# A change to a kernel

A Trainium2 kernel in Tile. Each change is traced through the code before it is run; then its result is given, and at the end why.

## The inputs

From the reference program:

~~~python
D_MODEL = 1024
BATCH = 1
SEQ = 1024
DEPTH = 2
N_HEADS = 16
HEAD_DIM = D_MODEL // N_HEADS
HD = N_HEADS * HEAD_DIM
ROT_DIM = HEAD_DIM // 4
ROPE_THETA = 500000.0
Q_BLOCK = 128
N_KV_GROUPS = 2
HEADS_PER_GROUP = N_HEADS // N_KV_GROUPS
CMP_LEN = 32
CMP_STRIDE = 16
CMP_HIDDEN = 256
SLC_LEN = 64
SLC_TOPK = 16
WIN = 512
D_FF = 2816
CONV_W = 3
N_A_LAYERS = (DEPTH + 1) // 2
N_B_LAYERS = DEPTH // 2
RMS_EPS = 1e-6
NEG = -1e30
FORCED_SCORE = 1e6
FORGET_BIAS = 3.0
kernel_name = "yoco_fox_nsa_convffn"
_drawn_inputs = setup_inputs
def setup_inputs(seed: int = 0) -> dict:
    key = jax.random.key(seed)
    ks = jax.random.split(key, 32)
    f32 = jnp.float32
    nrm = lambda k, shape, s: jax.random.normal(k, shape, f32) * s
    gain = lambda k, shape: 1.0 + 0.02 * jax.random.normal(k, shape, f32)
    D, F, G = D_MODEL, D_FF, N_KV_GROUPS
    return {
        "x": jax.random.normal(ks[0], (BATCH, SEQ, D), f32),
        "positions": jnp.broadcast_to(jnp.arange(SEQ, dtype=jnp.int32), (BATCH, SEQ)),
        "a_norm": gain(ks[1], (N_A_LAYERS, D)),
        "a_w_in": nrm(ks[2], (N_A_LAYERS, D, 3 * HD + N_HEADS), D ** -0.5),
        "a_b_f": FORGET_BIAS + 0.1 * jax.random.normal(ks[3], (N_A_LAYERS, N_HEADS), f32),
        "a_q_gain": gain(ks[4], (N_A_LAYERS, HEAD_DIM)),
        "a_k_gain": gain(ks[5], (N_A_LAYERS, HEAD_DIM)),
        "a_w_out": nrm(ks[6], (N_A_LAYERS, HD, D), HD ** -0.5),
        "kv_norm": gain(ks[7], (D,)),
        "kv_w": nrm(ks[8], (D, 6 * G * HEAD_DIM), D ** -0.5),
        "kc_pe": nrm(ks[9], (CMP_LEN, HEAD_DIM), 0.02),
        "vc_pe": nrm(ks[10], (CMP_LEN, HEAD_DIM), 0.02),
        "kc_w1": nrm(ks[11], (CMP_LEN * HEAD_DIM, CMP_HIDDEN), (CMP_LEN * HEAD_DIM) ** -0.5),
        "kc_w2": nrm(ks[12], (CMP_HIDDEN, HEAD_DIM), CMP_HIDDEN ** -0.5),
        "vc_w1": nrm(ks[13], (CMP_LEN * HEAD_DIM, CMP_HIDDEN), (CMP_LEN * HEAD_DIM) ** -0.5),
        "vc_w2": nrm(ks[14], (CMP_HIDDEN, HEAD_DIM), CMP_HIDDEN ** -0.5),
        "kc_gain": gain(ks[15], (HEAD_DIM,)),
        "ks_gain": gain(ks[16], (HEAD_DIM,)),
        "kw_gain": gain(ks[17], (HEAD_DIM,)),
        "b_norm": gain(ks[18], (N_B_LAYERS, D)),
        "b_w_in": nrm(ks[19], (N_B_LAYERS, D, HD + 3 * N_HEADS), D ** -0.5),
        "b_b_gate": nrm(ks[20], (N_B_LAYERS, 3 * N_HEADS), 0.01),
        "b_q_gain": gain(ks[21], (N_B_LAYERS, HEAD_DIM)),
        "b_w_out": nrm(ks[22], (N_B_LAYERS, HD, D), HD ** -0.5),
        "f_norm": gain(ks[23], (DEPTH, D)),
        "f_w_up": nrm(ks[24], (DEPTH, D, 2 * F), D ** -0.5),
        "f_conv_w": nrm(ks[25], (DEPTH, CONV_W, 2 * F), CONV_W ** -0.5),
        "f_conv_b": nrm(ks[26], (DEPTH, 2 * F), 0.01),
        "f_w_down": nrm(ks[27], (DEPTH, F, D), F ** -0.5),
    }
def setup_inputs(seed=0):
    import zlib
    import numpy as np
    out = dict(_drawn_inputs(seed))
    spreads = {}
    factors = {'a_norm': 4.803,
     'a_q_gain': 8.0,
     'a_k_gain': 8.0,
     'kv_norm': 8.0,
     'kc_pe': 8.0,
     'vc_pe': 58.699,
     'kc_gain': 8.0,
     'ks_gain': 8.0,
     'kw_gain': 8.0,
     'b_norm': 8.0,
     'b_b_gate': 59.015,
     'b_q_gain': 8.0,
     'f_norm': 2.794,
     'f_conv_b': 5.599}
    for name, (base, spread) in spreads.items():
        noise = np.random.default_rng([zlib.crc32(name.encode()), seed]).standard_normal(out[name].shape)
        drawn = base * np.exp(spread * noise) if base else spread * noise
        out[name] = __import__('jax').numpy.asarray(drawn.astype(out[name].dtype))
    for name, factor in factors.items():
        out[name] = (out[name] * factor).astype(out[name].dtype)
    return out
~~~

## The kernel

This version passes the check below. Parts that the changes do not touch are left out, as marked.

~~~python
import math
from contextlib import ExitStack
import concourse.bass as bass
from concourse import mybir
FT = mybir.dt.float32
FR = mybir.dt.float32r
BF = mybir.dt.bfloat16
I32 = mybir.dt.int32
AF = mybir.ActivationFunctionType
OP = mybir.AluOpType
AX = mybir.AxisListType
PSUM = bass.MemoryType.PSUM
DRAM = bass.MemoryType.DRAM
P = 128
T = 1024
D = 1024
NT = T // P
ND = D // P
H = 16
HD = 64
G = 2
F = 2816
# ... lines 23 to 25 left out
NCMP = (T - 32) // 16 + 1
# ... lines 27 to 37 left out
REACH = {"PE": {"DVE": .2, "ACT": .2}, "ACT": {"PE": .27, "DVE": .14, "POOL": .16}, "DVE": {"PE": .26, "ACT": .13, "POOL": .18},
         "POOL": {"PE": .16, "DVE": .13, "ACT": .14}}
DMA = 2.2
PLAN = {
    "fox": dict(F=1e3, R=-1, M=.5, E=-1, N=1, K=-2, H=-.5, L=-1, V=2, G=-5, spread=.5, wo=3),
    "nsa": dict(F=1e3, R=-3, M=-.5, D=-5, K=.5, H=-2, L=.5, V=2, J=-1, G=2, spread=.5, wo=3, cmp=1),
}
class Buf:
# ... lines 46 to 54 stand in the diff
        self.ready, self.waits, self.then = 0.0, 0, []
# ... lines 56 to 63 stand in the diff
        return b
    def add(self, eng, dur, u, kind, fn, after=(), takes=(), uses=()):
        t = Task(eng, dur, u + self.plan.get(kind, 0), fn, takes, (*takes, *uses))
        for b in t.uses:
            b.left += 1
        for a in after:
            a.then.append(t)
            t.waits += 1
        self.tasks.append(t)
        return t
    def chain(self, u, steps, after=(), takes=(), uses=(), ready=0.0):
        for eng, dur, kind, fn in steps:
            t = self.add(eng, dur, u, kind, fn, after, takes, uses)
            t.ready, ready = ready, 0.0
            after, takes, uses = [t], (), (*takes, *uses)
        return t
    def start(self, t, free):
# ... lines 81 to 91 stand in the diff
        ready = {e: [t for t in self.tasks if t.eng == e and not t.waits] for e in free}
        for _ in self.tasks:
            best = None
            for e, l in ready.items():
                c = [(at, t) for t in l for at in [self.start(t, free[e])] if at is not None]
                if c:
                    first = min(at for at, _ in c)
                    at, _, t = min(((at, t.prio, t) for at, t in c if at <= first), key=lambda x: x[1])
                    if best is None or at < best[0]:
                        best = at, t
# ... lines 102 to 109 stand in the diff
            end += DMA if t.eng == "SP" else 0
            for b in t.uses:
                b.left -= 1
                b.free = max(b.free, end)
            for n in t.then:
                n.waits -= 1
                n.ready = max(n.ready, end + (REACH.get(t.eng, {}).get(n.eng, 0) if t.eng != n.eng else 0))
                if not n.waits:
                    ready[n.eng].append(n)
class Sum:
    def __init__(self, room):
        self.room, self.tasks, self.n = room, [], 0
    def rooms(self):
        return dict(uses=[self.room]) if self.tasks else dict(takes=[self.room])
# ... lines 124 to 126 left out
def f32(ap):
    return ap.bitcast(FT)
class Trunk:
    def __init__(self, tc, A):
        self.tc, self.nc, self.A = tc, tc.nc, A
    def pool(self, name, bufs=1, side=None, space=None):
        kw = {"space": space} if space is not None else {}
        if space is not DRAM:
            kw["reuse_waits"] = "tile"
        return self.tc.tile_pool(name=name, bufs=bufs, side=side, **kw)
    def mm3(self, out, a, b, start, stop):
        mm = self.nc.tensor.matmul
        mm(out, a[0], b[0], start=start, stop=False)
        mm(out, a[0], b[1], start=False, stop=False)
        mm(out, a[1], b[0], start=False, stop=stop)
    def split(self, src, hi, lo, lo_eng=None):
        nc = self.nc
        nc.scalar.copy(hi, src)
        (lo_eng or nc.vector).tensor_tensor(lo, src, f32(hi), op=OP.subtract)
    def pcopy(self, out, src):
        self.nc.gpsimd.tensor_scalar(out, src, 1.0, 0.0, op0=OP.mult, op1=OP.add)
# ... lines 148 to 162 left out
        nc, A = self.nc, self.A
# ... lines 164 to 196 left out
        ps = pp.tile([P, 512], FT, name="ps_t", tag="ps_t")
# ... lines 198 to 203 left out
        return [p.tile(shape, FR, name=f"{name}_{x}", tag=f"w{tag}_{x}") for x in "hl"]
    def wraw(self, shape):
        return self.wp.tile(shape, FT, name="w_raw", tag="w_raw")
    def wblock(self, lp, parts, engines=None):
# ... lines 208 to 233 left out
    def xk(self, xT, x, n, k, m=None):
        w = ND // len(xT[x][n])
        return xT[x][n][k // w][:, k % w if m is None else slice(k % w, k % w + m)]
    def xcol(self, xT, x, i, k, m=None):
        return self.xk(xT, x, i // 4, k, m)[..., i % 4 * P:(i % 4 + 1) * P]
    def norm_T(self, sp, ptile, src, i, xT, gain=None, tag="nt_xg", bufs=2, eng=None):
        self.norm_rows(sp.tile([P, D], FT, name="nt_xg", tag=tag, bufs=bufs), sp, src, gain, eng)(ptile, xT, i)
    def norm_rows(self, xg, sp, src, gain=None, eng=None):
        nc = self.nc
        eng = eng or nc.vector
        ss = sp.tile([P, 1], FT, name="nt_ss", bufs=2)
        nc.scalar.activation(xg, src, AF.Square, accum_out=ss)
        r = self.rstd(sp, ss, 1, 1.0 / D)
        if gain is not None:
            if eng is nc.vector:
                eng.scalar_tensor_tensor(xg, src, r, gain, op0=OP.mult, op1=OP.mult)
            else:
                eng.tensor_scalar(xg, src, r, 1.0, op0=OP.mult, op1=OP.mult)
                eng.tensor_tensor(xg, xg, gain, op=OP.mult)
        else:
            eng.tensor_scalar(xg, src, r, 1.0, op0=OP.mult, op1=OP.mult)
        return lambda ptile, xT, i: self.T_split(ptile, xg, xT, i)
# ... lines 256 to 264 left out
    def fox_in(self, xT, qT, kT, vS, extras):
        nc, A = self.nc, self.A
        w_in = A["a_w_in"][0]
        with self.pool("fi_s", 2) as sp, self.pool("fi_w", 3) as wp, \
# ... lines 269 to 275 left out
            ptile = lambda: pp.tile([P, 512], FT, name="ps_t", tag="ps_t")
# ... lines 277 to 290 left out
                    ps = pm.tile([P, 512], FT, name="ps_m")
# ... lines 292 to 326 left out
                ps = pp.tile([P, 4, P], FT, name="ps_t", tag="ps_t")
# ... lines 328 to 351 left out
            order = [0, 2, 1, 3, 4, 5]
# ... lines 353 to 365 left out
                    ps = pm.tile([P, 512], FT, name="ps_m")
# ... lines 367 to 374 left out
            for _ in beside:
                pass
# ... lines 377 to 379 left out
        ss = sp.tile([P, n], FT, name="hn_ss")
        nc.vector.tensor_reduce(ss, o, axis=AX.X, op=OP.add)
        r = self.rstd(sp, ss, n, 1.0 / HD)
        nc.vector.tensor_tensor(o, ps, r[:, :, None].to_broadcast([P, n, HD]), op=OP.mult)
# ... lines 384 to 398 stand in the diff
        sm = {}
        def scores():
            for m in ("nm", "ss", "rs"):
                sm[m] = self.ap_o.tile([P, 2], FT, name=m, bufs=8)
            masks = [m for z, (r, _) in enumerate(rows) for m in product(ps.t, z, r)]
            for out, mask, stop in masks:
                nc.tensor.matmul(out, self.identb, mask, start=False, stop=stop)
        a = F.add("PE", cols / 2400, u, "R", scores, after=load, takes=[ps], uses=uses)
        if joint:
            a = F.add("DVE", .066 + 1.0417e-3 * sum(n for _, n in rows), u, "M", lambda: nc.vector.tensor_reduce(
                sm["nm"], joint(ps.t), axis=AX.X, op=OP.max, negate=True), after=[a], uses=[ps])
        done = []
        for z, (r, n) in enumerate(rows):
            c = slice(z, z + 1)
            b = a if joint else F.add("DVE", .066 + 1.0417e-3 * n, u, "M", lambda z=z, c=c: nc.vector.tensor_reduce(
                sm["nm"][:, c], src(ps.t, z), axis=AX.X, op=OP.max, negate=True), after=[a], uses=[ps])
# ... lines 415 to 423 left out
    def key_tasks(self, u, x, blocks, v, pv, c0, after, uses, then=None, then_after=(), then_uses=()):
        F, nc = self.flow, self.nc
        n = len(blocks) * P
        t, p2 = F.buf("t"), F.buf("p2")
        def turn():
            for r, b in enumerate(blocks):
                nc.tensor.transpose(t.t[:, r * P:(r + 1) * P], b(), self.ident)
        def product():
            first, last = pv.step()
# ... lines 433 to 441 left out
        rooms = pv.rooms()
        rooms["uses"] = [*rooms.get("uses", ()), p2, *then_uses]
        pv.tasks.append(F.add("PE", .006 + n / 1200 + (.44 if then else 0), u + 1 + x, "V", product, after=[l, *then_after, *pv.tasks[:1]], **rooms))
    def join_tasks(self, u, out, pv, heads, n, after, takes, uses):
        nc = self.nc
        half = lambda a: slice(a * HD, (a + 1) * HD)
        def copy():
            for a in heads:
                nc.scalar.copy(out(a)[half(a)], pv(a)[half(1 - a)])
        def add():
            for a in heads:
                nc.vector.tensor_tensor(out(a)[half(a)], pv(a)[half(a)], out(a)[half(a)], op=OP.add)
        return self.flow.chain(u, [("ACT", (.052 + .8333e-3 * n) * len(heads), "J", copy),
                                   ("DVE", (.07 + 1.0417e-3 * n) * len(heads), "J", add)], after, takes, uses)
    def fox_heads(self, p):
        self.hp = p
        self.qbs = [p.tile([66, 512], FR, name=f"qb{n}", bufs=1) for n in range(4)]
# ... lines 459 to 478 stand in the diff
                    p, a = divmod(h, 2)
                    n = 512 * (g + 1)
                    ql = slice(512 * g, n)
                    qk, vb = F.buf("qk"), F.buf("v4")
                    ld = lambda out, src: ("SP", .06, "Q", lambda: nc.sync.dma_start(out(), src))
                    loaded = F.chain(u, [
                        ld(lambda qk=qk: f32(qk.t[0]), qT[p, a, :, ql]),
                        *[ld(lambda x=x, n=n, qk=qk: f32(qk.t[2][x * HD:(x + 1) * HD, :n]), kT[p, a, :HD, :n]) for x in range(2)],
                        ld(lambda qk=qk: f32(qk.t[1][:HD]), qT[p, a, :HD, ql]),
# ... lines 488 to 490 left out
                    def product(ps, z, r, g=g, qk=qk):
                        qa, qb, ka, kb = qk.t
# ... lines 493 to 495 left out
                        for lo in range(0, n, 512):
                            cl = slice(lo, min(n, lo + 512))
# ... lines 498 to 502 left out
                    rows = []
                    width = lambda r: (4 * g + r + 1) * P
                    for rs in [[r] for r in range(4)] if g else [[0, 1], [2, 3]]:
                        rs = [(r, width(r)) for r in rs]
                        rows += self.row_tasks(u, rs, product, sum(2 * n + 140 + (260 if n == P else 0) for _, n in rs),
                                               lambda ps, z, rs=rs: ps[:, 512 * z:512 * z + rs[z][1]],
                                               lambda r, n, pts=pts: pts[r].t[:, :n], pts, [loaded], [qk])
                    pv = Sum(F.buf("v"))
                    nj = 4 * g + 4
                    for j in range(nj):
                        r0 = max(0, j - 4 * g)
# ... lines 514 to 561 stand in the diff
        for k, (load, head, tail) in enumerate(steps):
            raw = F.buf("raw")
            out.append(F.chain(k * F.plan["wo"], [("SP", .06, "Q", lambda f=load, b=raw: f(b.t)), ("ACT", .947, "W", lambda f=head, b=raw: f(b.t)),
                                                  ("POOL", 2.303, "W", lambda f=tail, b=raw: f(b.t))], takes=[raw]))
        return out
    def wout_tiles(self, lp, w):
        nc = self.nc
        tiles = []
        for k in range(8):
            p = self.wp if k < 3 else lp
            tiles.append([p.tile([P, D], FR, name=f"wo_{x}", tag=f"wg_{x}" if k < 3 else f"wo{k}_{x}") for x in "hl"])
        def steps(k):
            h, l = tiles[k]
# ... lines 575 to 609 stand in the diff
                    nc.sync.dma_start(h[i], h_dram[i])
                self.norm_T(sp, lambda: pp.tile([P, 512], FT, name="ps_t", tag="ps_t"), h[i], i, xT, gain,
# ... lines 612 to 641 stand in the diff
        st = {}
        def square():
            if begin:
                begin()
            st["ss"] = self.ap_o.tile([P, 1], FT, name="nt_ss", bufs=2)
            nc.scalar.activation(xg.t, x.t, AF.Square, accum_out=st["ss"])
        def scale():
            nc.vector.scalar_tensor_tensor(xg.t, x.t, self.rstd(self.ap_o, st["ss"], 1, 1.0 / D), g.t, op0=OP.mult, op1=OP.mult)
        load = F.add("SP", .06, u, "Q", lambda: nc.sync.dma_start(x.t, src), after, [x])
        load = F.add("SP", .06, u, "Q", lambda: self.gain_row(g.t, gain), [load], [g])
        d = F.chain(u, [("ACT", 1.09, "Q", square), ("DVE", 2.5, "Q", scale)], [load], [xg], [x, g])
        for c in (0, 4):
            ps = F.buf("t")
            def turn(c=c, ps=ps):
                for k in range(4):
                    nc.tensor.transpose(ps.t[:, k * P:(k + 1) * P], xg.t[:, (c + k) * P:(c + k + 1) * P], self.ident)
            t = F.add("PE", .44, u, "F", turn, after=[d], takes=[ps], uses=[xg])
            src4 = lambda ps=ps: ps.t.rearrange("p (k t) -> p k t", t=P)
            hi, lo = (lambda x=x, c=c: self.xcol(xT, x, i, c, 4) for x in range(2))
# ... lines 661 to 667 stand in the diff
        CH = 2
        with self.pool("ff_w", 3) as wp, self.pool("ff_a", 3) as ap, self.pool("ff_pu", 3, space=PSUM) as pu, \
                self.pool("ff_pd", 2, space=PSUM) as pd:
            def up(f):
                accs = []
                ws = []
                for s in range(2):
                    w = self.wraw([P, ND, P])
# ... lines 676 to 678 left out
                    self.split(w, wh, wl, nc.gpsimd)
                    ws.append((wh, wl, pu.tile([P, T], FT, name="ps_u", tag="ps_u")))
                w = wp.tile([P, D], FT, name="wd_raw", tag="wd_raw", bufs=1)
                nc.sync.dma_start(w, w_dn[f * P:(f + 1) * P, :])
                end = f == NF - 1
                down_weights = self.wtile(0, None, [P, D], "wd") if end else [wp.tile([P, D], FR, name=f"wd_{x}", bufs=3) for x in "hl"]
                self.split(w, *down_weights, nc.gpsimd)
                order = [(s, n) for s in range(2) for n in range(2)]
# ... lines 687 to 693 stand in the diff
                        self.mm3(ps[:, cl], (wh[:, k], wl[:, k]), [self.xk(xT, x, n, k) for x in range(2)], k == 0, k == ND - 1)
                    if s not in seen:
                        seen.add(s)
                        continue
                    c = s * NF + f
                    acc = ap.tile([P, T], FT, name="acc", tag="acc", bufs=4)
                    nc.scalar.activation(acc, ps, AF.Identity, bias=cb[:, c:c + 1], scale=cw[2][:, c:c + 1])
                    for j, sh in ((1, 1), (0, 2)):
                        nc.vector.scalar_tensor_tensor(acc[:, sh:], ps[:, :T - sh], cw[j][:, c:c + 1], acc[:, sh:],
# ... lines 703 to 707 left out
                gh, gl = (ap.tile([P, T], FR, name=f"g{x}", tag="acc" if end else f"g{x}", bufs=4 if end else 3) for x in "hl")
                self.split(ga, gh, gl)
                return (gh, gl), down_weights
            def down(ch, last):
                for i in range(NT):
                    tl = slice(i * P, (i + 1) * P)
                    for c in range(2):
                        cl = slice(c * 512, (c + 1) * 512)
                        ps = pd.tile([P, 512], FT, name="ps_d", tag="ps_d")
                        for n, (g, w) in enumerate(ch):
                            self.mm3(ps, (g[0][:, tl], g[1][:, tl]), (w[0][:, cl], w[1][:, cl]), n == 0, n == len(ch) - 1)
                        nc.vector.tensor_tensor(h[i][:, cl], ps, h[i][:, cl], op=OP.add)
                    if last and out is not None:
# ... lines 721 to 728 stand in the diff
                cur = []
                for n, f in enumerate(fs):
                    cur.append(up(f))
                    if pend and n == (len(fs) - 1 if m == len(chunks) - 1 else 0):
# ... lines 733 to 735 left out
    def rope_tables(self, cp, tp, pp):
        nc, A = self.nc, self.A
# ... lines 738 to 742 left out
        ps = pp.tile([P, 512], FT, name="ps_t", tag="ps_t")
# ... lines 744 to 755 left out
        shape = [P, NT + 1, 8]
        ang = tp.tile(shape, FT, name="ang")
        nc.vector.tensor_tensor(ang, p9[:, :, None].to_broadcast(shape), inv[:, None, :].to_broadcast(shape), op=OP.mult)
        self.turns = []
        yield
        for name, turn, shift in (("sin", 0.0, 0.0), ("cos", 0.25, math.pi / 2)):
# ... lines 762 to 781 left out
    def rotate(self, sp, x, i, n, p=P, turn=None):
# ... lines 783 to 804 left out
        nc, A = self.nc, self.A
# ... lines 806 to 821 left out
                ps = pm.tile([P, 512], FT, name="ps_m")
# ... lines 823 to 826 left out
                ps = pt.tile([P, 512], FT, name="ps_t", tag="ps_t")
# ... lines 828 to 857 left out
                raw = sp.tile([P, 256], FT, name="raw", tag="raw", bufs=2)
# ... lines 859 to 861 left out
                def turn(i, raw):
                    pr = pt.tile([P, 2, P], FT, name="ps_t", tag="ps_t")
                    for c in range(2):
                        nc.tensor.transpose(pr[:, c], raw[:, c * P:(c + 1) * P], self.ident)
                    for c, n in enumerate(("kc", "vc")):
                        for g in range(G):
                            rows = slice(g * HD, (g + 1) * HD)
                            t0 = g * T + i * P
                            nc.scalar.copy(R[n][:HD, t0:t0 + P], pr[rows, c])
                            e = 1 if t0 == 0 else 0
                            nc.vector.tensor_copy(R[n][HD:, t0 + e - 1:t0 + P - 1], pr[rows, c, e:])
# ... lines 873 to 895 left out
                def turn():
                    for k in range(4):
                        nc.tensor.transpose(ps()[:, k * P:(k + 1) * P], q[:, k * P:(k + 1) * P], self.ident)
# ... lines 899 to 902 left out
                return [("PE", .44, "F", turn), ("ACT", .478, "Q", lambda: nc.scalar.activation(hi(), ps(), AF.Copy, scale=gq)),
                        ("DVE", .602, "Q", lambda: nc.vector.scalar_tensor_tensor(lo(), ps(), gq, f32(hi()), op0=OP.mult, op1=OP.subtract)),
                        ("SP", .24, "Q", store)]
            def spill_here(q, i, b):
                ps = pt.tile([P, 512], FT, name="ps_t", tag="ps_t")
                hi, lo = (sp.tile([P, 512], FR, name=f"sp_{x}", bufs=1) for x in "hl")
# ... lines 909 to 939 left out
    def compress_steps(self, kv, sp, wp, cc, pt, pc, pe, R, gain):
        nc, A = self.nc, self.A
# ... lines 942 to 944 left out
        for c in ("kc", "vc"):
# ... lines 946 to 983 left out
                pr = pt.tile([P, 2, P], FT, name="ps_t", tag="ps_t")
# ... lines 985 to 995 left out
            def second(c=c):
# ... lines 997 to 1005 left out
                else:
                    for g in range(G):
                        src = po[g * HD:g * HD + NCMP, :HD]
                        for a in range(2):
                            v = kv["vc"][g][a]
                            self.pcopy(v, self.zero.to_broadcast([P, P]))
                            rows = slice(a * HD, a * HD + NCMP)
# ... lines 1013 to 1017 left out
            ps = pt.tile([P, 512], FT, name="ps_t", tag="ps_t")
# ... lines 1019 to 1026 left out
        def chain(*fs):
            return lambda: [f() for f in fs]
# ... lines 1029 to 1033 left out
    def nsa_attn(self, kv, q_dram, spills, wo, steps, res, dst, norms):
        nc = self.nc
        with ExitStack() as es:
            self.attn_flow(es, "nsa", dict(pt0=(6, [P, T], FT, False), pt1=(5, [P, 640], FT, False), p2=(4, [P, 512], FR, True),
                                           q=(3, [P, 4, P], FR, False), c=(1, [P, 4, P], FR, True), ot=(2, [P, 2, P], FT, False),
                                           o=(2, [P, 8, P], FR, True)))
            F, plan = self.flow, self.flow.plan
            gate = kv["gate"]
            self.raw_ring()
# ... lines 1043 to 1049 stand in the diff
                j0 = max(0, i - 4) if br else 0
                kh, kl = kv["k"][br][qb.g]
                edge = br and i >= 4
                def product(ps, z, r):
                    hq = qb.t[:, r, :]
                    off = 512 - (4 - j0) * P if (i + 1 - j0) * P > 512 and br else 512 * z
                    masks = []
                    for lo in (j0 // 4 * 512, 512):
# ... lines 1058 to 1061 left out
                        cl = slice(c0 % 512, c0 % 512 + c1 - c0)
                        first, last = edge and c0 == j0 * P, c1 == (i + 1) * P
# ... lines 1064 to 1098 left out
                a = F.add("DVE", .6, u, "M", lambda: nc.vector.tensor_tensor(e(), sc(), sm["m"][:, :, None].to_broadcast(wide), op=OP.subtract),
                          after=[a], takes=[eb], uses=[ps])
                none = [("DVE", .6, "D", lambda: nc.vector.scalar_tensor_tensor(e(), mask_c[:, None, :].to_broadcast(wide), 0.0, e(),
                                                                               op0=OP.is_equal, op1=OP.mult))] if i == 0 else []
# ... lines 1103 to 1105 left out
                def turn():
                    for r in range(4):
                        nc.tensor.transpose(t.t[:, r * P:(r + 1) * P], eb.t[:, r * P:(r + 1) * P], self.ident)
# ... lines 1109 to 1111 left out
                                       ("DVE", .602, "L", lambda: nc.vector.tensor_tensor(hl(1), t.t, f32(hl(0)), op=OP.subtract))],
# ... lines 1113 to 1147 left out
            for i in range(NT - 1, -1, -1):
                o = F.buf("o")
                done = []
                for g in range(G):
                    qs, loaded = [], []
                    for b in range(2):
# ... lines 1154 to 1156 left out
                        loaded.append(F.add("SP", .06, u, "Q", lambda qb=qb, src=src: nc.sync.dma_start(f32(qb.t), src),
                                            after=[spilled[k] for k in spilled if k == (i, g)], takes=[qb]))
# ... lines 1159 to 1162 left out
                    for b in range(2):
                        pv = Sum(F.buf("v"))
# ... lines 1165 to 1170 left out
                if i == 4:
                    uses = [t for t in F.tasks if t.eng == "PE"]
# ... lines 1173 to 1175 left out
    def kv_tiles(self, p, U):
# ... lines 1177 to 1181 left out
        kv["spare"] = U(2, [2 * T], "R_vc", FT)
        kv["kc"] = [p.tile([P, P], FR, name=f"kc{x}") for x in "hl"]
        kv["vc"] = [[p.tile([P, P], FR, name=f"vc{g}{a}") for a in range(2)] for g in range(G)]
        kv["gate"] = p.tile([P, NT, 3 * H], FT, name="gate")
        return kv
    def build(self, out):
        A, nc = self.A, self.nc
        with self.pool("const", 1) as cp, self.pool("dram", 1, space=DRAM) as dp, self.pool("w", 3) as self.wp:
# ... lines 1190 to 1196 stand in the diff
            def extras(sp, pp):
                yield from self.rope_tables(cp, sp, pp)
                todo = [(A["f_conv_w"][l, j], 2 * NF, f"cw{l}{j}") for l in range(2) for j in range(3)]
                todo += [(A["f_conv_b"][l], 2 * NF, f"cb{l}") for l in range(2)]
                todo += [(A["kv_norm"], ND, "g_kv"), (A["b_norm"][0], ND, "g_b")]
                todo += [(A[f"{c}_pe"].rearrange("l d -> (l d)"), 16, f"pe_{c}") for c in ("kc", "vc")]
                cols = {}
# ... lines 1204 to 1207 left out
                self.kv_cols = cols["g_kv"], cols["g_b"], {c: cols[f"pe_{c}"] for c in ("kc", "vc")}
            heads, x_pool, u_pool, wo_pool = (ExitStack() for _ in range(4))
            nc.scalar.preload_act_table_set("natural_log_exp_and_others")
            self.consts(cp, cp, None)
            self.zeros(cp)
            self.fox_heads(heads.enter_context(self.pool("heads", 3, side="right")))
            xp = x_pool.enter_context(self.pool("xt_i", 1, side="right"))
            self.fox_in(self.xtiles(xp), qT, kT, vS, extras)
# ... lines 1216 to 1229 stand in the diff
                if i == 0:
                    self.rope_sin()
                nc.sync.dma_start(h_dram[1][i], h[i])
                if i:
# ... lines 1234 to 1240 stand in the diff
                x_pool.close()
                wo, steps = self.wout_tiles(wo_pool.enter_context(self.pool("wo_b", 1, side="right")), A["b_w_out"][0])
                xT = [[None, None] for x in range(2)]
                def later_half():
                    xT[0][1] = [U(0, [ND, 512], "xT_u0")]
                    xT[1][1] = [U(n, [ND // 2, 512], f"xT_u{n}") for n in (1, 2)]
                def norm_args(i):
                    return h_dram[2][i], A["f_norm"][1], xT, later_half if i == NT - 1 else None
                self.nsa_attn(kv, q_dram, spills, wo, steps, lambda i: h_dram[1][i], lambda i: h_dram[2][i], norm_args)
            wo_pool.close()
            with self.pool("h_b", 1) as hp:
                xp = x_pool.enter_context(self.pool("xt_b", 1, side="right"))
# ... lines 1253 to 1259 stand in the diff
       "vc_pe", "kc_w1", "kc_w2", "vc_w1", "vc_w2", "kc_gain", "ks_gain", "kw_gain", "b_norm", "b_w_in", "b_b_gate",
       "b_q_gain", "b_w_out", "f_norm", "f_w_up", "f_conv_w", "f_conv_b", "f_w_down"]
def kernel(**inputs):
    import numpy as np
# ... lines 1264 to 1267 left out
    arrays, args = {}, {}
    for name in INS:
        a = np.ascontiguousarray(inputs[name])
        arrays[f"in_{name}"] = a
        args[name] = nc.dram_tensor(f"in_{name}", a.shape, mybir.dt.from_np(a.dtype), kind="ExternalInput").ap()
# ... lines 1273 to 1277 left out
~~~

## The check

Each version is built for the chip and then run in the instruction-level simulator with its race detector on. The run must end, and the outputs must be finite and agree with the reference within bounds. A version can fail by a data race, a semaphore race, a deadlock, NaN or inf, wrong values, a read of memory that it has not written, or a refusal by the build. The simulator fills memory that was never written with NaN and refuses most reads of bytes that still belong to an earlier tile. Tile gives a tile its slot at its first write; tiles of one tag take their slots in the order in which the code first writes them, while other ready work may be reordered; a deadlock over slots is found when the kernel is built.

## Change 1, to the kernel above

~~~diff
--- before.py
+++ after.py
@@ -46,9 +46,21 @@
     def __init__(self, ring):
         self.ring, self.left, self.free, self.t = ring, 0, 0.0, None
 class Ring:
-    def __init__(self, size, make, ordered):
-        self.size, self.make, self.ordered = size, make, ordered
-        self.made, self.taken = [], []
+    def __init__(self, make, size=0, ordered=True):
+        self.turn = size > 0
+        self.make = [make] * size if size else make
+        self.rooms, self.ordered = [None] * len(self.make), ordered
+        self.made, self.n = [], 0
+    def room(self):
+        rooms = [self.n % len(self.rooms)] if self.turn else range(len(self.rooms))
+        c = [(b.free + .2 if b else 0.0, k) for k in rooms for b in [self.rooms[k]] if b is None or not b.left]
+        return min(c) if c else (None, None)
+    def take(self, b, make=True):
+        k = self.room()[1]
+        self.rooms[k] = b
+        self.n += 1
+        if make:
+            b.t = self.make[k]()
 class Task:
     def __init__(self, eng, dur, prio, fn, takes, uses):
         self.eng, self.dur, self.prio, self.fn, self.takes, self.uses = eng, dur, prio, fn, takes, uses
@@ -56,8 +68,8 @@
 class Flow:
     def __init__(self, plan):
         self.plan, self.rings, self.tasks = plan, {}, []
-    def ring(self, name, size, make, ordered=True):
-        self.rings[name] = Ring(size, make, ordered)
+    def ring(self, name, *args, **kw):
+        self.rings[name] = Ring(*args, **kw)
     def buf(self, name):
         b = Buf(self.rings[name])
         b.ring.made.append(b)
@@ -81,11 +93,12 @@
         at = max(free, t.ready)
         for b in t.takes:
             r = b.ring
-            k = len(r.taken) - r.size
-            if r.ordered and r.made[len(r.taken)] is not b or k >= 0 and r.taken[k].left:
+            if r.ordered and r.made[r.n] is not b:
                 return None
-            if k >= 0:
-                at = max(at, r.taken[k].free + .2)
+            first, _ = r.room()
+            if first is None:
+                return None
+            at = max(at, first)
         return at
     def run(self):
         free = {t.eng: 0.0 for t in self.tasks}
@@ -102,8 +115,7 @@
             at, t = best
             ready[t.eng].remove(t)
             for b in t.takes:
-                b.ring.taken.append(b)
-                b.t = b.ring.make()
+                b.ring.take(b)
             t.fn()
             end = at + t.dur
             free[t.eng] = end
@@ -384,15 +396,17 @@
     def attn_flow(self, es, tag, rooms):
         en = es.enter_context
         self.ap_o = en(self.pool("at_sm", 2))
-        ps_s, ps_t, ps_v = (en(self.pool(f"at_p{x}", n, space=PSUM)) for x, n in (("s", 2), ("t", 3), ("v", 1)))
         self.flow = Flow(PLAN[tag])
-        self.flow.ring("s", 2, lambda: ps_s.tile([P, T], FT, name="ps_s", tag="ps_s"))
-        self.flow.ring("t", 3, lambda: ps_t.tile([P, 512], FT, name="ps_t", tag="ps_t"), False)
-        self.flow.ring("v", 1, lambda: ps_v.tile([P, 512], FT, name="pv"))
-        for name, (n, shape, dt, pair) in rooms.items():
-            p = en(self.pool(f"at_{name}", n))
-            self.flow.ring(name, n, lambda p=p, name=name, shape=shape, dt=dt, pair=pair:
-                           [p.tile(shape, dt, name=f"{name}_{x}") for x in "hl"] if pair else p.tile(shape, dt, name=name))
+        def ring(name, n, shape, dt, pair=False, space=None, **kw):
+            def room(k):
+                p = en(self.pool(f"at_{name}{k}", 1, space=space))
+                return lambda: [p.tile(shape, dt, name=f"{name}_{x}") for x in "hl"] if pair else p.tile(shape, dt, name=name)
+            self.flow.ring(name, [room(k) for k in range(n)], **kw)
+        ring("s", 2, [P, T], FT, space=PSUM)
+        ring("t", 3, [P, 512], FT, space=PSUM, ordered=False)
+        ring("v", 1, [P, 512], FT, space=PSUM)
+        for name, room in rooms.items():
+            ring(name, *room)
     def row_tasks(self, u, rows, product, cols, src, dst, pts, load, uses, gate=None, joint=None):
         F, nc = self.flow, self.nc
         ps = F.buf("s")
@@ -459,20 +473,21 @@
         for t in self.qbs:
             self.pcopy(t[HD:66, :], self.one[HD:66, :].to_broadcast([2, 512]))
         self.loaded = 0
-    def fox_attn(self, qT, kT, vS, o_dram, wo_steps, early):
+    def fox_attn(self, qT, kT, vS, o_late, wo_steps, early):
         nc, hp = self.nc, self.hp
         sp = lambda out, src: lambda: nc.sync.dma_start(out(), src)
         with ExitStack() as es:
             rooms = {f"pt{r}": (2, [P, (5 + r) * P], FT, False) for r in range(4)}
-            rooms.update(p2=(6, [P, 512], FR, True), oo=(2, [P, 512], FT, False),
-                         oi=(1, [P, 8, P], FT, False), ohl=(1, [P, 8, P], FR, True))
+            rooms.update(p2=(5, [P, 512], FR, True), ohl=(1, [P, 8, P], FR, True))
             self.attn_flow(es, "fox", rooms)
             F = self.flow
-            F.ring("v4", 4, lambda: hp.tile([P, NT, P], FR, name="v", bufs=4))
-            F.ring("qk", 3, lambda: [hp.tile([P, 512], FR, name="qa"), self.next_qb(), hp.tile([P, T], FR, name="ka"), hp.tile([66, T], FR, name="kb")])
+            F.ring("v4", lambda: hp.tile([P, NT, P], FR, name="v", bufs=4), 4)
+            F.ring("qk", lambda: [hp.tile([P, 512], FR, name="qa"), self.next_qb(), hp.tile([P, T], FR, name="ka"),
+                                  hp.tile([66, T], FR, name="kb")], 3)
             self.raw_ring()
             wo = self.wo_tasks(wo_steps)
-            oo, written = {}, {g: [] for g in range(2)}
+            outs = [es.enter_context(self.pool("o_early", 1)).tile([P, 8, 512], FT, name="o_early"), o_late]
+            written = [[], []]
             u = 0
             for g in range(2):
                 for h in range(H):
@@ -514,48 +529,47 @@
                         self.key_tasks(u, (j + .5) / nj * F.plan["spread"],
                                        [lambda r=r, j=j, pts=pts: pts[r].t[:, j * P:(j + 1) * P] for r in range(r0, 4)],
                                        lambda j=j, vb=vb: vb.t[:, j, :], pv, r0 * P, [*rows[r0:], loaded_v], [*pts[r0:], vb])
-                    if a == 0:
-                        oo = F.buf("oo")
-                    done = self.join_tasks(u + 1, lambda _, oo=oo: oo.t, lambda _, pv=pv: pv.room.t, [a], 512,
-                                           pv.tasks if a == 0 else [*pv.tasks, first],
-                                           [oo] if a == 0 else [], [pv.room] if a == 0 else [pv.room, oo])
-                    if a == 1:
-                        ql = slice(512 * g, 512 * (g + 1))
-                        written[g].append(F.add("SP", .06, u + 1, "Q", lambda p=p, ql=ql, oo=oo: nc.sync.dma_start(o_dram[p, :, ql], oo.t),
-                                                after=[done, first], uses=[oo]))
-                    first = done
+                    written[g].append(self.join_tasks(u + 1, lambda _, out=outs[g][:, p]: out, lambda _, pv=pv: pv.room.t, [a], 512,
+                                                      pv.tasks, [], [pv.room]))
                     u += 1
-                for i, tiles, res, dst in (early[:-1], early[-1:])[g]:
-                    o, hl = F.buf("oi"), F.buf("ohl")
-                    cols = o_dram[:, :, i * P:(i + 1) * P].rearrange("a p t -> p a t")
-                    d = F.chain(1e3 + u, [
-                        ("SP", .06, "Q", lambda o=o, cols=cols: nc.sync.dma_start(o.t, cols)),
-                        ("ACT", .947, "Q", lambda o=o, hl=hl: nc.scalar.copy(hl.t[0], o.t)),
-                        ("DVE", 1.135, "Q", lambda o=o, hl=hl: nc.vector.tensor_tensor(hl.t[1], o.t, f32(hl.t[0]), op=OP.subtract))],
-                        [*written[0], *rows] if g else written[0], [o, hl])
-                    self.proj_tasks(u, tiles, hl, res, dst, [d, *wo])
+                for i, tiles, res, dst in (early[:4], early[4:])[g]:
+                    hl = F.buf("ohl")
+                    parts = [(slice(0, 8), written[0])] if g == 0 else [(slice(0, 7), written[1][:14]), (slice(7, 8), written[1][14:])]
+                    ready = []
+                    for n, (ks, done) in enumerate(parts):
+                        src = outs[g][:, ks, i % 4 * P:(i % 4 + 1) * P]
+                        steps = [("ACT", .09 + .107 * (ks.stop - ks.start), "Q", lambda hl=hl, ks=ks, src=src: nc.scalar.copy(hl.t[0][:, ks], src)),
+                                 ("DVE", .07 + .133 * (ks.stop - ks.start), "Q", lambda hl=hl, ks=ks, src=src: nc.vector.tensor_tensor(
+                                     hl.t[1][:, ks], src, f32(hl.t[0][:, ks]), op=OP.subtract))]
+                        ready.append(F.chain(1e3 + u, steps, done, *(([], [hl]) if n else ([hl],))))
+                    self.proj_tasks(u, tiles, hl, res, dst, [*wo, ready[0]], ready[1:])
             F.run()
     def next_qb(self):
         self.loaded += 1
         return self.qbs[self.loaded % 4]
     def raw_ring(self):
-        self.flow.ring("raw", 3, lambda: self.wraw([P, D]))
-    def proj_tasks(self, u, wo, o, res, dst, after):
+        self.flow.ring("raw", lambda: self.wraw([P, D]), 3)
+    def proj_tasks(self, u, wo, o, res, dst, after, late=()):
         F, nc = self.flow, self.nc
         x = F.buf("raw")
         load = F.add("SP", .06, u, "Q", lambda: nc.sync.dma_start(x.t, res), after=after[:1], takes=[x])
-        after = [*after, load]
+        sums = []
         for c in range(2):
             cl = slice(c * 512, (c + 1) * 512)
             ps = F.buf("t")
             def product(k, cl=cl, ps=ps):
                 self.mm3(ps.t, [t[:, k] for t in o.t], [t[:, cl] for t in wo[k]], k == 0, k == 7)
             for k in range(8):
-                t = F.add("PE", .645, u, "G" if k else "F", lambda k=k, f=product: f(k), after=after, takes=[] if k else [ps], uses=[o, ps] if k else [o])
+                t = F.add("PE", .645, u, "G" if k else "F", lambda k=k, f=product: f(k), after=[*after, *late] if late and k == 7 else after,
+                          takes=[] if k else [ps], uses=[o, ps] if k else [o])
                 after = [t]
-            after = [F.add("DVE", .602, u, "Q", lambda cl=cl, ps=ps: nc.vector.tensor_tensor(x.t[:, cl], ps.t, x.t[:, cl], op=OP.add),
-                           after=after, uses=[ps, x])]
-        return F.add("SP", .06, u, "Q", lambda: nc.sync.dma_start(dst, x.t), after=after, uses=[x])
+                if late and k == 6:
+                    next_half = t
+            sums.append(F.add("DVE", .602, u, "Q", lambda cl=cl, ps=ps: nc.vector.tensor_tensor(x.t[:, cl], ps.t, x.t[:, cl], op=OP.add),
+                              after=[t, load], uses=[ps, x]))
+            if late:
+                after = [next_half]
+        return F.add("SP", .06, u, "Q", lambda: nc.sync.dma_start(dst, x.t), after=sums, uses=[x])
     def wo_tasks(self, steps):
         F = self.flow
         out = []
@@ -575,35 +589,14 @@
             return (lambda t: nc.sync.dma_start(t, w[k * P:(k + 1) * P, :]), lambda t: nc.scalar.copy(h, t),
                     lambda t: nc.gpsimd.tensor_tensor(l, t, f32(h), op=OP.subtract))
         return tiles, [steps(k) for k in range(8)]
-    def out_tile(self, wo, src, pm, sink, size=2, mtag="ps_t"):
-        oh, ol = src()
-        yield
-        for c in range(2):
-            cl = slice(c * 512, (c + 1) * 512)
-            ps = pm.tile([P, 512], FT, name="ps_m", tag=mtag)
-            for k in range(8):
-                self.mm3(ps, (oh[:, k], ol[:, k]), (wo[k][0][:, cl], wo[k][1][:, cl]), k == 0, k == 7)
-                if k == 7:
-                    sink(ps, cl)
-                if k % size == size - 1:
-                    yield
-    def from_dram(self, o_dram, i, sp):
-        def src():
-            p = sp()
-            o = p.tile([P, 8, P], FT, name="o_in", tag="nt_xg")
-            self.nc.sync.dma_start(o, o_dram[:, :, i * P:(i + 1) * P].rearrange("a p t -> p a t"))
-            oh, ol = (p.tile([P, 8, P], FR, name=f"o{x}") for x in "hl")
-            self.split(o, oh, ol)
-            return oh, ol
-        return src
     def gain_row(self, t, ap):
         self.nc.sync.dma_start(t, ap[None, :].to_broadcast([P, D]))
         return t
-    def out_rest(self, wo, o_dram, res, h_dram, done, h, gain, xT):
+    def out_rest(self, wo, o_late, res, h_dram, done, h, gain, xT):
         nc = self.nc
         with self.pool("op_s", 2) as sp, self.pool("op_pt", 3, space=PSUM) as pp, self.pool("op_pm", 4, space=PSUM) as pm:
             gain = self.gain_row(sp.tile([P, D], FT, name="gain_f", bufs=1), gain)
-            norms = list(range(NT - 2))
+            norms = list(range(NT // 2))
             def norm():
                 i = norms.pop(0)
                 if i < done:
@@ -612,30 +605,36 @@
                             eng=nc.vector)
             def tile(i):
                 nc.sync.dma_start(h[i], res(i))
-                def sink(ps, cl):
+                o = [sp.tile([P, 8, P], FR, name=f"o{x}") for x in "hl"]
+                self.split(o_late[:, :, i % 4 * P:(i % 4 + 1) * P], *o)
+                yield
+                for c in range(2):
+                    cl = slice(c * 512, (c + 1) * 512)
+                    ps = pm.tile([P, 512], FT, name="ps_m")
+                    for k in range(8):
+                        self.mm3(ps, [t[:, k] for t in o], [t[:, cl] for t in wo[k]], k == 0, k == 7)
                     nc.vector.tensor_tensor(h[i][:, cl], ps, h[i][:, cl], op=OP.add)
-                return self.out_tile(wo, self.from_dram(o_dram, i, lambda: sp), pm, sink, 8, "ps_m")
+                yield
             gens = [tile(i) for i in range(done, NT)]
+            next(gens[0])
             for n, g in enumerate(gens):
-                if n == 0:
-                    next(g)
                 if n + 1 < len(gens):
                     next(gens[n + 1])
-                if norms[0] < done + n:
-                    norm()
-                for _ in g:
-                    pass
+                norm()
+                next(g)
             while norms:
                 norm()
     def last_norms(self, h, src, rows, gain, xT, ap, wp, pd):
         gain = self.gain_row(wp.tile([P, D], FT, name="gain_l", tag="wd_raw", bufs=1), gain)
+        turns = []
         for i in rows:
             if src is not None:
                 self.nc.sync.dma_start(h[i], src[i])
-            self.norm_T(ap, lambda: pd.tile([P, 512], FT, name="ps_d", tag="ps_d"), h[i], i, xT, gain, "acc", 4,
-                        self.nc.vector)
+            turn = self.norm_rows(ap.tile([P, D], FT, name="nt_xg", tag="acc", bufs=4), ap, h[i], gain)
+            turns.append(lambda i=i, turn=turn: turn(lambda: pd.tile([P, 512], FT, name="ps_d", tag="ps_d"), xT, i))
         for i in range(4, NT) if src is not None else ():
             self.nc.sync.dma_start(h[i], src[i])
+        return turns
     def norm_tasks(self, u, src, gain, xT, begin, i, after):
         F, nc = self.flow, self.nc
         x, g, xg = (F.buf("raw") for _ in range(3))
@@ -661,7 +660,7 @@
             F.chain(u, [("ACT", .478, "Q", lambda a=src4, hi=hi: nc.scalar.copy(hi(), a())),
                         ("DVE", .602, "Q", lambda a=src4, hi=hi, lo=lo: nc.vector.tensor_tensor(lo(), a(), f32(hi()), op=OP.subtract))],
                     [t], uses=[ps])
-    def ffn(self, layer, xT, h, conv, out=None, head=None, tail=None):
+    def ffn(self, layer, xT, h, conv, head, out=None, tail=None):
         nc, A = self.nc, self.A
         w_up, w_dn = A["f_w_up"][layer], A["f_w_down"][layer]
         cw, cb = conv
@@ -687,7 +686,9 @@
                 if f == 0:
                     order = [(s, n) for n in ((1, 0) if layer else (0, 1)) for s in range(2)]
                 seen = set()
-                for s, n in order:
+                for m, (s, n) in enumerate(order):
+                    while f == 0 and m == 2 and turns:
+                        turns.pop(0)()
                     wh, wl, ps = ws[s]
                     cl = slice(n * 512, (n + 1) * 512)
                     for k in range(ND):
@@ -721,8 +722,7 @@
                         nc.sync.dma_start(out[i * P:(i + 1) * P, :], h[i])
                     if last and tail is not None:
                         tail(i, ap, pu)
-            if head is not None:
-                head(ap, wp, pd)
+            turns = head(ap, wp, pd)
             chunks = [list(range(a, min(a + CH, NF))) for a in range(0, NF, CH)]
             pend = None
             for m, fs in enumerate(chunks):
@@ -1043,7 +1043,7 @@
             spilled = {}
             for i, b, f in spills:
                 raw = F.buf("raw")
-                raw.ring.taken.append(raw)
+                raw.ring.take(raw, False)
                 spilled[i, b] = f(F, raw)
             ready = self.wo_tasks(steps)
             def scores(i, br, qb):
@@ -1190,7 +1190,6 @@
             qT = dp.tile([8, 2, 2 * HD, T], FT, name="s_q")
             kT = dp.tile([8, 2, 2 * HD + 2, T], FT, name="s_k")
             vS = dp.tile([T, H, P], FT, name="s_v")
-            o_dram = dp.tile([8, P, T], FT, name="s_o")
             q_dram = dp.tile([NT, G, 2, HD, 8, P], FT, name="s_qb")
             h_dram = [dp.tile([NT, P, D], FT, name=f"s_h{n}") for n in range(3)]
             conv = []
@@ -1216,14 +1215,15 @@
             x_pool.close()
             res = lambda i: A["x"][0, i * P:(i + 1) * P, :]
             wo, steps = self.wout_tiles(wo_pool.enter_context(self.pool("wo_a", 1)), A["a_w_out"][0])
-            early = [(i, wo, res(i), h_dram[0][i]) for i in range(4)]
-            self.fox_attn(qT, kT, vS, o_dram, steps, early)
+            o_late = wo_pool.enter_context(self.pool("o_late", 1)).tile([P, 8, 512], FT, name="o_late")
+            early = [(i, wo, res(i), h_dram[0][i]) for i in range(5)]
+            self.fox_attn(qT, kT, vS, o_late, steps, early)
             heads.close()
             u = u_pool.enter_context(self.pool("u", 1, side="right"))
             U = lambda n, shape, name, dt=FR: u.tile([P, *shape], dt, name=name, tag=f"U{n}")
             h = [t[:, i] for n, w in ((0, 4), (1, 2), (2, 2)) for t in [U(n, [w, D], f"h{n}", FT)] for i in range(w)]
             xT = self.xtiles(x_pool.enter_context(self.pool("xt_a", 1, side="right")))
-            self.out_rest(wo, o_dram, res, h_dram[0], 4, h, A["f_norm"][0], xT)
+            self.out_rest(wo, o_late, res, h_dram[0], 5, h, A["f_norm"][0], xT)
             wo_pool.close()
             def tail(i, sp, pp):
                 ptile = lambda: pp.tile([P, T], FT, name="ps_u", tag="ps_u")
@@ -1234,7 +1234,7 @@
                     self.norm_T(sp, ptile, h[i - 1], i - 1, xT, None, "acc", 4, nc.gpsimd)
                 if i == NT - 1:
                     self.norm_T(sp, ptile, h[i], i, xT, None, "acc", 4, nc.gpsimd)
-            self.ffn(0, xT, h, conv[0], None, lambda *p: self.last_norms(h, None, (6, 7), A["f_norm"][0], xT, *p), tail)
+            self.ffn(0, xT, h, conv[0], lambda *p: self.last_norms(h, None, (4, 5, 6, 7), A["f_norm"][0], xT, *p), None, tail)
             with self.pool("kv", 1) as kp:
                 kv = self.kv_tiles(kp, U)
                 spills = self.nsa_in(None, xT, kv, q_dram)
@@ -1253,7 +1253,7 @@
                 for x in range(2):
                     xT[x][0] = [xp.tile([P, ND, 512], FR, name=f"xT{x}0")]
                 h = [hp.tile([P, D], FT, name=f"h{i}") for i in range(NT)]
-                self.ffn(1, xT, h, conv[1], out[0], lambda *p: self.last_norms(h, h_dram[2], (3, 2, 1, 0), A["f_norm"][1], xT, *p))
+                self.ffn(1, xT, h, conv[1], lambda *p: self.last_norms(h, h_dram[2], (3, 2, 1, 0), A["f_norm"][1], xT, *p), out[0])
             x_pool.close()
             u_pool.close()
 INS = ["x", "positions", "a_norm", "a_w_in", "a_b_f", "a_q_gain", "a_k_gain", "a_w_out", "kv_norm", "kv_w", "kc_pe",
~~~

### Trace

1. Hunks in order.
- `Ring` becomes a list of rooms, each with its own maker. `turn` mode keeps round-robin for v4, qk and raw. `start` and `run` use `room()` and `take()`.
- `attn_flow`: one bufs=1 pool per room; PSUM rings s (2), t (3), v (1).
- `fox_attn`: `o_dram`, rings oo and oi go; SBUF tiles `o_early` and `o_late` ([P, 8, 512] fp32) come; p2 drops from 6 to 5; five early tiles instead of four.
- `proj_tasks`: a `late` argument; the residual load gates only the add.
- `out_tile` and `from_dram` go; `out_rest` reads `o_late`, and its norms shrink from `range(NT - 2)` to `range(NT // 2)`.
- `last_norms` returns deferred transposes; `ffn` pops them at m == 2 of f == 0.
- `nsa_attn`: `take(raw, False)`.
- `build`: `s_o` goes, done = 5, last norms are (4, 5, 6, 7).

2. Rings. For v4, size 4: at n = 0..3 the rooms are None, giving time 0; at n = 4, room 0 is offered only if its buffer has `not b.left`. That equals the old `taken[n - size]` test. For list rings, `min(c)` picks the earliest free room, and a room is refilled only after every use of its holder has been emitted. Emission order therefore puts each release before the next first write, which rules out a slot cycle from this. The closures bind `p` per `room(k)` call. Pool names such as `at_pt00` and `at_p20` do not clash.

3. PSUM banks. s: 2 rooms × 4 KiB = 4 banks; t: 3; v: 1. The sum is 8, all the banks that the Trainium skill's PSUM page gives, and the same as before.

4. SBUF during fox. The heads pool has qbs 8 + qa 6 + ka 12 + kb 12 + v 16 = 54 KiB. pt is 26, p2 20, ohl 8, `o_early` 16, `o_late` 16, wo_a 40, and w 12 + 24 = 36. The sum is 216 KiB plus constants, where the SBUF page gives about 208 usable of 224 with the default scratch. Is that a refusal? In the unchanged nsa phase the rings take 80.5 KiB, w 36, wo_b 40, U 32 and small kv tiles 4.5, which is 193 KiB before the K and V tiles of two branches. Those are hi/lo pairs over T = 1024 columns, at least 16 KiB for K and some more for V, unless they sit in U. That points to a limit above 208, but the lines that set the scratch (1264 to 1267) and the kv lines are left out. Space stays an open, moderate risk.

5. Raw ring with spills. `take(raw, False)` calls `room()`; a fourth spill with room 0 still holding `left` would index None. The tag `w_raw` has 3 slots and each spill occupies one. The spill list itself is left out; nothing printed shows more than three.

6. Joins into `outs`. For head h = 2p + a, `out=outs[g][:, p]`, and `join_tasks` writes `out(a)[half(a)]`, so a = 0 fills partitions 0-63 and a = 1 fills 64-127. All 16 heads fill [P, 8, 512]. Group 0 reads after `written[0]`, all 16 joins. Group 1 reads chunks 0..6 after joins 0..13 and chunk 7 after joins 14 and 15. Columns `i % 4 * P` are 0 for i = 4, the first 128 rows of the second half. These indices are right.

7. Second chain of i = 4. It has `uses=[hl]` and waits on `written[1][14:]` only, while the first chain takes `hl`. Could the second run before `hl.t` exists? That would need the single ohl room still held by i = 3 when head 15 joins. The four earlier projections have all of g = 1 as filler time. The modelled schedule cannot be rebuilt from the printed lines; possible, but not shown.

8. `proj_tasks` with `late`. For c = 0, k = 0..6 follow `ready[0]` and k = 7 adds `ready[1]`; c = 1 starts from `next_half` in another t bank. Two groups are open at once, but in different banks, so the first matmul's clearing of bits (PSUM page: one bank per zero region) does not cross. The adds wait on `[t, load]`, and the store waits on both sums.

9. `out_rest` with done = 5. The generators are i = 5, 6, 7. `next(gens[0])` loads h[5]; the n = 0 trip starts h[6], runs norm 0, finishes tile 5; n = 1 starts h[7], norm 1, tile 6; n = 2 runs norm 2, tile 7; the final `while norms` runs norm 3. `norm()` does `if i < done: nc.sync.dma_start(h[i], h_dram[i])`, so h[0] to h[3] are loaded. `tile(i)` writes h[5], h[6] and h[7].
Who writes h[4]? Tile 4 is early: `early = [(i, wo, res(i), h_dram[0][i]) for i in range(5)]`, whose result is stored only to `h_dram[0][4]`. Before the change, done was 4: index 4 was a generator, and norms ran 0..5. Now neither list includes 4.

10. Next reader of h[4]. `last_norms(h, None, (4, 5, 6, 7), ...)` has `if src is not None:` around its load, and src is None, so no load takes place. Its first row is 4: `norm_rows(..., h[i], gain)` issues `nc.scalar.activation(xg, src, AF.Square, accum_out=ss)` on h[4]. The printed path between (`wo_pool.close()`, `tail` defined but called only from `down`, `ffn` up to `turns = head(ap, wp, pd)`) has no write of h[4]. In `h = [t[:, i] for n, w in ((0, 4), (1, 2), (2, 2)) ...]`, h[4] is the first half of tile h1; the load of h[5] writes only the second half. The U pool opens on the right side after `heads.close()`, over former heads space, so those bytes were never written under this tile.

11. Remaining places. In `ffn`, layer 0's order at f = 0 is (0,0), (1,0), (0,1), (1,1); turns run at m = 2, before columns 512 and up are read. Layer 1's order starts with n = 1 and turns give rows 0..3 before n = 0. Both fit. With acc at 4 bufs, four nt_xg tiles are held, and every turn is popped before the first `acc` is needed after m = 3.

12. Weighing. The unloaded h[4] occurs on every schedule: the residual stream of rows 512 to 639 is absent from SBUF when layer 0's last norms read it. The simulator would meet it at that ACT Square, as an unwritten read or as bytes of an earlier tile; NaN further on would be only a consequence. Space (step 4) and the hl order (step 7) would come earlier, at the build, but are only possible. The forecast is a read of memory never written.

Verdict before the run: it reads memory that it has not written, or goes out of bounds (chance of passing: 4 in 100).

### Result

The version read memory that it had not written, or went out of bounds.

~~~text
RuntimeError: Attempt to read data for sbuf tensor h1_7246 (id: 1442) accessed memory that's potentially conflicting with
  - v_6223 (line 484, 
~~~

## Trying a fix

Steps 9 and 10 found it: `h1_7246` is the tile whose unloaded half is h[4], and `v_6223`, whose line is 484, is the earlier tile on those bytes. The message is cut after that number. `out_rest` has to load row 4.

~~~diff
--- before.py
+++ after.py
@@ -625,4 +625,6 @@
             while norms:
                 norm()
+            for i in range(NT // 2, done):
+                nc.sync.dma_start(h[i], h_dram[i])
     def last_norms(self, h, src, rows, gain, xT, ap, wp, pd):
         gain = self.gain_row(wp.tile([P, D], FT, name="gain_l", tag="wd_raw", bufs=1), gain)
~~~

With `done` = 5 the new loop loads only h[4], from the `h_dram[0][4]` that the early projection stored, so all eight rows are filled before `last_norms`. It adds one DMA and no tile, so no space total changes. Tile orders it after the store and before the Square. What remains is a fault that this read hid, such as one in the deferred turns; the printed lines show none there. Chance of passing: 88 in 100.

The patched version passed the check.

The pass confirms that the missing load of h[4] was the fault, and its build bears out the space and order that the forecast left open; the patched version was not run on a chip. The patch cures the fault, since row 4 now holds the early projection before the norm reads it. It gives up no part of the change and adds one load. The printed code shows no other row left unloaded.

## Why change 1 failed

The rule is the code's own: the part of a tile that is read must be written before the read, and a result stored only to DRAM has to be loaded again before an SBUF reader uses it. Before the change `range(done, NT)` started at 4, where the first four rows end, so every row was either loaded by `norm()` or made by `tile(i)`. The change both raised `done` to 5 and cut `norms` from `range(NT - 2)` to `range(NT // 2)`; with the old `norms`, `norm()` would still have loaded row 4. A chip would be harmed too, by the code: rows 512 to 639 would enter the norm and the residual as leftover bytes.

The trace in hindsight. Steps 9 and 10 decided it by listing both load ranges and finding 4 in neither.

Step 11 is false in "before the first `acc` is needed after m = 3": at m = 2, s = 0 is already in `seen`, so the first `acc` is made in trip m = 2. The turns are popped earlier in that same trip, so its conclusion stands.

Step 4 rested on left-out lines for the limit, step 5 on the left-out spill list, step 7 on a schedule not rebuilt. The patched version leaves those places as they were; the failing version had already reached the simulator, so its build had settled space, the spill rooms and the `hl` order. A chip run of them: not run.

To carry over. When a change moves a tile from the late path to an early one that stores to DRAM, or shortens a loop that loads tiles, list every index that each remaining loop loads into SBUF, and match it against each later reader, including one whose load is skipped by `src is not None`.
